# A change to a kernel

A Trainium2 kernel in raw Bass. Each change is traced through the code before it is run; then its result is given, and at the end why.

## The inputs

From the reference program:

~~~python
D_MODEL = 1024
BATCH = 1
SEQ = 256
DEPTH = 2
DEC_BATCH = 8
DEC_SEQ = 8
PAST_LEN = 2048
PAGE_SIZE = 128
N_A_LAYERS = DEPTH // 2
N_B_LAYERS = DEPTH - N_A_LAYERS
D_FF = 2816
CONV_W = 31
N_HEADS = 16
HEAD_DIM = D_MODEL // N_HEADS
N_KV = 4
GROUP = N_HEADS // N_KV
CMP_STRIDE = 16
L_CMP = 2 * CMP_STRIDE
CMP_HID = 128
SEL_BLK = 64
N_SELECT = 16
WINDOW = 512
W_BLK = 128
N_BAND = WINDOW // W_BLK + 1
SEL_QBLK = 16
N_KV_ROWS = 6
N_PAGED = 4
EPS = 1e-6
NEG = -1e30
FORCE = 1e9
F32 = jnp.float32
kernel_name = 'yoco_conformer_conv_nsa_step'
_drawn_inputs = setup_inputs
def setup_inputs(seed: int = 0) -> dict:
    key = jax.random.key(seed)
    ks = jax.random.split(key, 32)
    n_pages = PAST_LEN // PAGE_SIZE
    n_pool = (5 * DEC_BATCH * n_pages) // 4
    wbuf = min(WINDOW, PAST_LEN)
    def nrm(i, shape, scale=1.0):
        return jax.random.normal(ks[i], shape, F32) * scale
    page_table = jax.random.permutation(ks[3], n_pool)[:DEC_BATCH * n_pages]
    page_table = page_table.reshape(DEC_BATCH, n_pages).astype(jnp.int32)
    return {
        'x_prompt': nrm(0, (BATCH, SEQ, D_MODEL)),
        'x_sample': nrm(1, (DEC_BATCH, DEC_SEQ, D_MODEL)),
        'cache_kv': nrm(2, (n_pool, PAGE_SIZE, N_PAGED, N_KV, HEAD_DIM)),
        'page_table': page_table,
        'state_kv_win': nrm(4, (DEC_BATCH, wbuf, N_KV_ROWS - N_PAGED, N_KV, HEAD_DIM)),
        'state_conv': nrm(5, (N_A_LAYERS, DEC_BATCH, CONV_W - 1, D_MODEL), 0.5),
        'norm_g': 1.0 + nrm(6, (DEPTH, 3, D_MODEL), 0.02),
        'w_ff_in': nrm(7, (DEPTH, 2, D_MODEL, 2 * D_FF), D_MODEL ** -0.5),
        'w_ff_out': nrm(8, (DEPTH, 2, D_FF, D_MODEL), D_FF ** -0.5),
        'w_pw1': nrm(9, (N_A_LAYERS, D_MODEL, 2 * D_MODEL), D_MODEL ** -0.5),
        'w_dw': nrm(10, (N_A_LAYERS, CONV_W, D_MODEL), CONV_W ** -0.5),
        'b_dw': nrm(11, (N_A_LAYERS, D_MODEL), 0.01),
        'ln_g': 1.0 + nrm(12, (N_A_LAYERS, D_MODEL), 0.02),
        'ln_b': nrm(13, (N_A_LAYERS, D_MODEL), 0.01),
        'w_pw2': nrm(14, (N_A_LAYERS, D_MODEL, D_MODEL), D_MODEL ** -0.5),
        'g_kv': 1.0 + nrm(15, (D_MODEL,), 0.02),
        'w_kv': nrm(16, (D_MODEL, N_KV_ROWS * N_KV * HEAD_DIM), D_MODEL ** -0.5),
        'w_cmp1': nrm(17, (2, L_CMP, HEAD_DIM, CMP_HID), (L_CMP * HEAD_DIM) ** -0.5),
        'b_cmp1': nrm(18, (2, CMP_HID), 0.01),
        'w_cmp2': nrm(19, (2, CMP_HID, HEAD_DIM), CMP_HID ** -0.5),
        'b_cmp2': nrm(20, (2, HEAD_DIM), 0.01),
        'pe_cmp': nrm(21, (2, L_CMP, HEAD_DIM), 0.1),
        'w_qg': nrm(22, (N_B_LAYERS, D_MODEL, N_HEADS * HEAD_DIM + 3 * N_HEADS), D_MODEL ** -0.5),
        'w_o': nrm(23, (N_B_LAYERS, N_HEADS * HEAD_DIM, D_MODEL), (N_HEADS * HEAD_DIM) ** -0.5),
        'g_final': 1.0 + nrm(24, (D_MODEL,), 0.02),
    }
def setup_inputs(seed=0):
    import zlib
    import numpy as np
    out = dict(_drawn_inputs(seed))
    spreads = {}
    factors = {'b_dw': 4.247,
     'ln_g': 4.234,
     'ln_b': 8.0,
     'g_kv': 8.276,
     'b_cmp1': 59.328,
     'b_cmp2': 35.039,
     'g_final': 8.031,
     'pe_cmp': 6.192}
    for name, (base, spread) in spreads.items():
        noise = np.random.default_rng([zlib.crc32(name.encode()), seed]).standard_normal(out[name].shape)
        drawn = base * np.exp(spread * noise) if base else spread * noise
        out[name] = __import__('jax').numpy.asarray(drawn.astype(out[name].dtype))
    for name, factor in factors.items():
        out[name] = (out[name] * factor).astype(out[name].dtype)
    return out
~~~

## The kernel

This version passes the check below. Parts that the changes do not touch are left out, as marked.

~~~python
from contextlib import ExitStack
import numpy as np
import concourse.bass as bass
from concourse import mybir
from concourse.alu_op_type import AluOpType as ALU
ACT = mybir.ActivationFunctionType
F32 = mybir.dt.float32
F32R = mybir.dt.float32r
I32 = mybir.dt.int32
AX_X = mybir.AxisListType.X
P = 128
D = 1024
# ... lines 13 to 17 left out
T = SEQ + TS
# ... lines 19 to 22 left out
NKV = 4
NZ = 4
NH = NKV * NZ
HD = 64
# ... lines 27 to 41 left out
QSCALE = HD ** -0.5
# ... lines 43 to 51 left out
CREDIT = 2
NG = 3 * NH
GW = (KT - 1) * NG + P
def host_constants():
    f = np.float32
    p = np.arange(P)
    slope = np.exp2(f(-8.0) * (np.arange(NH, dtype=f) + f(1)) / f(NH)).astype(f)
    g, z, q = p // 32, p // 8 % 4, p % 8
    sl = slope[g * NZ + z][:, None]
# ... lines 61 to 81 left out
    parts = [
# ... lines 83 to 85 left out
        ("head_rows", np.concatenate([np.arange(P)[:, None] == (r * NH + p // 8)[None] for r in range(3)], axis=1)),
        ("own_query", q[:, None] == np.arange(NQ)[None]),
        ("token_row", (p % 8)[:, None] * 32 + np.arange(CS)[None] * 2),
        ("neg_slope", np.broadcast_to(-slope, (P, NH))),
        ("pair_slope", np.broadcast_to(-slope.reshape(2, 2, NZ).transpose(0, 2, 1).reshape(NH), (P, NH))),
# ... lines 91 to 125 left out
    def add(self, sem, k=1):
        self.n[sem.name] = self[sem] + k
        return self[sem]
    def wait(self, eng, sem, k=1):
        eng.wait_ge(sem, self.add(sem, k))
def program(nc, ins, outs, where):
    with ExitStack() as ctx:
# ... lines 133 to 145 left out
        GF, GR = both("G", 14968)
# ... lines 147 to 152 left out
        kT = sb("kT", P, 2, 2, T)
        w2 = sb("w2", P, 2, HD)
# ... lines 155 to 173 left out
        ctop = sb("ctop", P, 2, NH)
        csums = sb("csums", P, 2, NH)
# ... lines 176 to 180 left out
        PS = [PSA[:, i, :] for i in range(8)]
# ... lines 182 to 236 left out
        qT = area(GF, 8192, KT, T)
# ... lines 238 to 241 left out
        S = area(SF, 4096, PAST + WIN)
# ... lines 243 to 255 left out
        names = """hi_ready lo_ready x_step gate_step h_raw h_hi w1_loaded w1p_loaded w1_high w1_low rt_high wg_hi
            cst_ready passed kv_stored conv_stored consts_loaded vecs_loaded x_loaded misc_loaded hist_loaded
            slab_used evac_done act_glu turned turned_out sq_ready ssum_ready mean_ready std_ready h_ready
            conv_step ln_step hist_out cen_ready idx_ready slot_ready rt_turned rt_ready rl_ready vnew_ready
            z_ready gelu_ready kv_ready kv_out conv_turned conv_rows stored rows_turned rows_out y_ready tok_mean tok_std tok_root y_stored y_half zc_ready zc_out z_turned hgp_ready
            gate_logits gate_scaled scaled gate_sig gate_spread dve_step p_scores p_biased p_max p_exp
# ... lines 262 to 285 left out
        def sp_program(sp):
# ... lines 287 to 313 left out
            first, rest = slice(0, 2 * P), slice(2 * P, const.shape[1])
# ... lines 315 to 326 left out
            for h in range(2):
                sp.dma_start(vr[V_B2:V_B2 + 1, h * HD:h * HD + HD], ins["b_cmp2"][0:1, :]).then_inc(m["vecs_loaded"], 16)
# ... lines 329 to 345 left out
            for g in range(NKV):
                sp.dma_start(b2v[0:1, g * HD:g * HD + HD], ins["b_cmp2"][1:2, :]).then_inc(m["misc_loaded"], 16)
# ... lines 348 to 357 left out
            sp.wait_ge(m["lo_ready"], PH["pw1"].end + CREDIT)
# ... lines 359 to 371 left out
            def queries(i, u):
                for h in range(2):
                    for g in range(2):
                        sp.dma_start(W256[u][RAW][:, :, h * P + g * HD:h * P + g * HD + HD],
                                     wq[:, :, bass.ds(i * 512 + (g * 256 + (2 * u + h) * HD), HD)]) \
# ... lines 377 to 389 left out
            sp.wait_ge(m["evac_done"], OUTS_DOWN10 + CREDIT)
# ... lines 391 to 393 left out
            sp.wait_ge(m["evac_done"], OUTS_DOWN10 + 4 + CREDIT)
            sp.dma_start(selb, ins["const"][:, const.shape[1]:]).then_inc(m["selb_loaded"], 16)
            sp.wait_ge(m["lo_ready"], PH["q"].end + CREDIT)
# ... lines 397 to 405 left out
            wo = ins["w_o"][0].rearrange("(q g z d) n -> q g d z n", q=2, g=2, z=NZ)
            def out_proj(i, u):
                for q in range(2):
                    for g in range(2):
                        sp.dma_start(W256[u][RAW][g * HD:g * HD + HD, q * NZ:q * NZ + NZ, :],
# ... lines 411 to 420 left out
        def pool_program(pool):
# ... lines 422 to 426 left out
            pool.wait_ge(m["evac_done"], OUTS_DOWN00 + CREDIT)
# ... lines 428 to 463 left out
            pool.wait_ge(m["evac_done"], OUTS_DOWN10 + 4 + CREDIT)
            for q in range(2):
                for g in range(2):
                    at = (2 * q + g) * 32
                    pool.tensor_copy(qbd[g * HD:g * HD + HD, :, at:at + 32].rearrange("p b (z r) -> p b z r", z=NZ),
                                     qT[g * HD:g * HD + HD, q * NZ:q * NZ + NZ, SEQ:]
                                     .rearrange("p z (b r) -> p b z r", b=NB)).then_inc(m["qbd_ready"], 1)
            def weigh(u):
                pool.wait_ge(m["p_weights"], u + 1)
                for t in range(2):
                    n = P * (t + 1)
                    for br in range(2):
                        x = SPh[:, u % 4, 256 * t + br * n:256 * t + br * n + n]
                        w = pool.tensor_scalar(x, x, small[:, u % 4, 12 + 2 * t + br:13 + 2 * t + br], 1.0, ALU.mult, ALU.mult)
                    w.then_inc(m["p_scaled"], 1)
            pool.wait_ge(m["qbd_ready"], 4)
            for u in range(NH):
# ... lines 481 to 489 left out
        def pe_program(pe):
            seen = Seen()
            outs_ = [0]
            pe.sem_inc(m["slab_used"], CREDIT)
# ... lines 494 to 497 left out
            def slabs(name, work, first=None):
                ph, o = PH[name], outs_[0]
                def pair_of_slabs(i, first=None):
                    for u in range(2):
                        pe.wait_ge(m["lo_ready"], ph.upto(i, u) + CREDIT)
                        pe.wait_ge(m["evac_done"], i * 2 + (o + u + 1))
# ... lines 504 to 507 left out
                outs_[0] += ph.n
# ... lines 509 to 524 left out
            def down(name, between=None):
                ph, o = PH[name], outs_[0]
                def tile(i, u, gate_rows=None):
                    pe.wait_ge(m["evac_done"], i * 2 + (o + u + 1))
                    for h in range(2):
                        pe.wait_ge(m["lo_ready"], i * 4 + (ph.base + 2 * u + h + 1 + CREDIT))
                        if gate_rows and h:
                            pe.wait_ge(m["evac_done"], gate_rows)
# ... lines 533 to 537 left out
                tile(0, 0, outs_[0] + CREDIT)
# ... lines 539 to 547 left out
                outs_[0] += KT
# ... lines 549 to 563 left out
            class Compression:
# ... lines 565 to 573 left out
                def first_layer(self, b, t):
                    n, j, c = self.n, t // 2, t % 2
                    pe.wait_ge(m["rt_ready"], b * 16 + (t + 1 + CREDIT))
# ... lines 577 to 587 left out
                def second_layer(self, b):
# ... lines 589 to 591 left out
                    for g in range(2):
                        mm = pe.matmul(PS[0][g * HD:g * HD + HD, 0:2 * n], w2[:, 0, :], h4[:, g, :, :],
# ... lines 594 to 596 left out
                    for g in range(NKV):
                        out = PS[1][0:n, g * HD:g * HD + HD]
                        pe.matmul(out, ones[0:1, 0:n], b2v[0:1, g * HD:g * HD + HD], start=True, stop=False)
# ... lines 600 to 659 left out
            cached = Compression(P, lambda z, c, j, rows_, start, stop: product(
                z, [w[:, c, j, :] for w in w1s], [rows_(x) for x in RTs], start, stop))
            cached.batch(0)
            with pe.Fori(0, NB - 2) as b:
                cached.batch(b + 1, b)
            cached.batch(NB - 1, NB - 2, lambda: channel_mean((m["ssum_ready"], 1), 3))
            cached.end(NB - 1)
            channel_mean((m["ln_step"], KT))
            slabs("pw2", pair, first=rows_in())
            ffn("01")
            def kv_slab(c, first=None):
                i, u = divmod(c, 2)
                pe.wait_ge(m["lo_ready"], PH["kv"].upto(i, u) + CREDIT)
                pe.wait_ge(m["evac_done"], outs_[0] + c + 1)
                pair(i, u, first).then_inc(m["slab_used"], 1)
            def kv_features(c, q, at, n):
                if c < 2:
                    return xcT[:, c, q * SEQ + at:q * SEQ + at + n] if at < SEQ else xsT[:, c, q, :]
                return (vT if c % 2 else kT)[:, c // 2 - 1, q, at:at + n]
            def kv_turned(c):
                pe.wait_ge(m["evac_done"], outs_[0] + c + 1 + CREDIT)
                if c > 1:
                    pe.wait_ge(m["rows_out"], c - 1)
                tokens, sample = PS[4 + 2 * (c % 2)], PS[5 + 2 * (c % 2)]
                for q in range(2):
                    for t, (at, n) in enumerate(TOK_TILES):
                        out = tokens[:, t * 256 + q * P:t * 256 + q * P + P] if t < 2 else sample[0:TS, q * P:q * P + P]
                        mm = pe.transpose(out, kv_features(c, q, at, n), ident)
                mm.then_inc(m["rows_turned"], 1)
            for c in range(6):
                kv_slab(c, None if c else rows_in(row_mean, KT - 1))
                if c:
                    kv_turned(c - 1)
            outs_[0] += 6
            pe.wait_ge(m["w1p_loaded"], 64)
            for s in range(CS):
                for h in range(2):
                    for c in range(2):
                        for g in range(2):
                            half, own = slice(g * HD, g * HD + HD), slice(64 * g + 32 * c, 64 * g + 32 * c + 32)
                            x = xcT[half, c, CS * h:CS * h + 2 * SEQ].rearrange("p (i s) -> p s i", s=CS)[:, s, :]
                            mm = pe.matmul(PS[0][own, 0:P], x, w1x[half, c, CS * h + s, :],
                                           start=s == 0 and h == 0, stop=s == CS - 1 and h == 1)
            mm.then_inc(m["zc_ready"], 1)
            outs_[0] -= 6
            kv_turned(5)
            outs_[0] += 6
            pe.wait_ge(m["zc_out"], 1)
            pe.transpose(PS[5][:, 0:P], zc, ident).then_inc(m["z_turned"], 1)
            ffn("10", mean=False)
            def query_slab(j, first=None):
                i, u = divmod(j, 2)
                pe.wait_ge(m["lo_ready"], PH["q"].upto(i, u) + CREDIT)
                pe.wait_ge(m["evac_done"], outs_[0] + j + 1)
                pair(i, u, first).then_inc(m["slab_used"], 1)
            query_slab(0, rows_in(row_mean))
            query_slab(1)
            for k in range(KT):
                mm = product(PS[5][:, 0:T], [w[:, k * NG:k * NG + P] for w in (wgh, wgl)], [x[:, k, :] for x in hR],
                             k == 0, k == KT - 1)
            mm.then_inc(m["gate_logits"], 1)
            query_slab(2)
            pe.wait_ge(m["hgp_ready"], 2)
            h4 = hgp[:, 0, :].rearrange("p (q g n) -> p g q n", q=2, g=2)
            for g in range(2):
                pe.matmul(PS[4][g * HD:g * HD + HD, 0:2 * NCP], w2[:, 0, :], h4[:, g, :, :], start=True, stop=True)
            for q in range(2):
                out = PS[4][:, P + q * HD:P + q * HD + HD]
                pe.matmul(out, ones[0:1, :], b2v[0:1, 0:HD], start=True, stop=False)
                for r in range(0, P, 2 * NCP):
                    mm = pe.matmul(out[r:r + 2 * NCP, :], hgp[:, 1, 2 * NCP * q:2 * NCP * q + 2 * NCP], w2[:, 1, :],
                                   start=False, stop=True)
            mm.then_inc(m["kv_ready"], 1)
            pe.wait_ge(m["gate_sig"], 1)
            for t in range(2):
                pe.transpose(PS[5][:, t * NG:t * NG + NG], gsig[:, t * P:t * P + P], ident[0:NG, 0:NG])
            for r in range(3):
                mm = pe.matmul(PS[5][:, P + r * TS:P + r * TS + TS], cn("head_rows", NG)[:, r * P:r * P + P],
                               gsig[:, SEQ:], start=True, stop=True)
            mm.then_inc(m["gate_spread"], 1)
# ... lines 740 to 754 stand in the diff
                    pe.wait_ge(m["p_PT"], 2 * (u - 1) + t + 1)
                for c in range(2 * (t + 1)):
                    mm = pe.transpose(PS[4 + t][:, c * P:c * P + P],
                                      SPh[:, u % 4, 256 * t + c * P:256 * t + c * P + P], ident)
                mm.then_inc(m["p_turned"], 1)
            def pair_values(z):
                q, out = z // NZ, PS[6 + z % 2]
                pe.wait_ge(m["p_PT"], 4 * z + 4)
                pe.wait_ge(m["pc_out"], 1)
                if z > 1:
                    pe.wait_ge(m["o_evac"], z - 1)
                own = slice(32 * (z % NZ), 32 * (z % NZ) + 32)
                pe.matmul(out[:, 0:SEQ], vcp[own, q, :], PCT[own, q, :], start=True, stop=False)
                for br in range(2):
                    for k in range(2):
                        for g in range(2):
                            grp = 2 * q + g
                            x = PTp[:, z % 2, g, br * 384 + k * 256:br * 384 + 256 + k * P]
                            mm = pe.matmul(out[g * HD:g * HD + HD, k * P:SEQ],
                                           rows[:, k, 3 + 2 * br, grp * HD:grp * HD + HD], x,
                                           start=False, stop=br == 1 and k == 1)
                mm.then_inc(m["p_out"], 1)
            def chunk(i, mms):
                if i > 1:
                    pe.wait_ge(m["s_biased"], i - 1)
                bank = PS[2 + i % 2]
                for at, n, b, keys in mms:
                    for q in range(2):
                        half = slice(q * HD, q * HD + HD)
                        mm = pe.matmul(bank[half, at:at + n], qbd[:, b, half], keys(q), start=True, stop=True)
                mm.then_inc(m["s_scores"], 1)
            def score_new(b):
                chunk(NCHUNK * b, [(N_NEW, TS, b, lambda q: kT[:, 0, q, SEQ:]), (N_WNEW, TS, b, lambda q: kT[:, 1, q, SEQ:]),
                                   (N_CMP, P, b, lambda q: kcT[:, b, q, :])])
            def score_pages(b, g):
                for out in (m["kt_out0"], m["kt_out1"]):
                    pe.wait_ge(out, 5 * b + g + 1)
                chunk(NCHUNK * b + 1 + g, [(0, 512, b, lambda q: KTb[:, q, 512 * g:512 * g + 512])])
            def score_window(b):
                for out in (m["kt_out0"], m["kt_out1"]):
                    pe.wait_ge(out, 5 * b + 5)
                chunk(NCHUNK * b + 5, [(0, WIN, b, lambda q: KTw[:, q, :])])
            def turn_keys(b, g, q):
                if 2 * g + q > 1 or b:
                    pe.wait_ge(m[("kt_out0", "kt_out1")[q]], 5 * b + g)
                if g < NGRP:
                    pe.wait_ge(K_loaded[g], 64 * (b + 1))
                    tiles = [kpg[:, 4 * g + c, q * P:q * P + P] for c in range(4)]
                else:
                    pe.wait_ge(win_loaded[b % 2], 16 * (b // 2 + 1))
                    tiles = [wst[b % 2][:, c, q * P:q * P + P] for c in range(4)]
                for c, t in enumerate(tiles):
                    mm = pe.transpose(PS[q][:, c * P:c * P + P], t, ident)
                mm.then_inc(m["kt_turned"], 1)
            def turn_probs(b, i, tiles):
                if 6 * b + i > 1:
                    pe.wait_ge(m["pt_out"], 6 * b + i - 1)
                for c, t in enumerate(tiles):
                    mm = pe.transpose(PS[5 + i % 2][0:t.shape[1], c * P:c * P + P], t, ident)
                mm.then_inc(m["pt_turned"], 1)
            def turn_pages(b, g):
                pe.wait_ge(m["s_exp"], 5 * b + 1 + g // 2)
                turn_probs(b, g, [S[:, (4 * g + c) * P:(4 * g + c + 1) * P] for c in range(4)])
            def turn_new(b):
                pe.wait_ge(m["s_exp"], 5 * b + 5)
                n = SN[:, b % 2, :]
                turn_probs(b, 4, [n[:, N_NEW:N_WNEW], n[:, N_WNEW:N_CMP], n[:, N_CMP:N_END]])
            def turn_window(b):
                turn_probs(b, 5, [S[:, PAST + c * P:PAST + c * P + P] for c in range(4)])
            def sum_heads(b):
                pe.wait_ge(m["c_scaled"], b + 1)
                if b == 0:
                    pe.wait_ge(m["p_biased"], 2 * NH)
                if b > 2:
                    pe.wait_ge(m["o_out"], 2 * (b - 2))
                pe.matmul((PS[4] if b else PS[3])[:, 0:P], SN[:, b % 2, N_CMP:N_END], cn("zsum"), start=True, stop=True) \
                    .then_inc(m["imp_sum"], 1)
            def importance(b):
                pe.wait_ge(m["imp_sumout"], b + 1)
                pe.matmul((PS[4] if b else PS[3])[:, P:P + NSEL], ips, cn("overlap"), start=True, stop=True).then_inc(m["imp_ready"], 1)
            def values(b, between=None):
                def value(branch, c, n, v, first=False, last=False):
                    for q in range(2):
                        mm = pe.matmul(PS[7][q * HD:q * HD + HD, branch * P:branch * P + P],
                                       PT[0:n, c * P + q * HD:c * P + q * HD + HD], v[:, q * P:q * P + P],
                                       start=first, stop=last)
                    return mm
                pe.wait_ge(m["pt_out"], 6 * b + 6)
                if b:
                    pe.wait_ge(m["o_copied"], b)
                value(1, 1, TS, rowsS[:, 5, :], first=True)
                for c in range(4):
                    mm = value(1, 3 + c, P, wst[b % 2][:, c, 256:512], last=c == 3)
                mm.then_inc(win_used[b % 2], 1)
                value(2, 2, P, vc[:, b, :], first=True, last=True)
                value(0, 0, TS, rowsS[:, 3, :], first=True)
                for g in range(NGRP):
                    page = vpg if b < NB - 1 else kpg
                    if b == 0:
                        pe.wait_ge(m["V_first_loaded"], 16 * NPAGE)
                    elif b < NB - 1:
                        pe.wait_ge(V_loaded[g], 64 * b)
                    else:
                        pe.wait_ge(K_loaded[g], 64 * (NB + 1))
                    for k in range(4 * g, 4 * g + 4):
                        mm = value(0, 7 + k, P, page[:, k, :], last=k == NPAGE - 1)
                    mm.then_inc(m["V_used"], 1)
                    if g == 2 and between:
                        between()
            def turn_out(b):
                pe.wait_ge(m["o_copied"], b + 1)
                pe.wait_ge(m["imp_taken"], min(b + 3, NB))
                pe.transpose(PS[4][:, 256:384], osb, ident).then_inc(m["o_turned"], 1)
            def first_sequence(step):
                if step == 0:
                    pe.wait_ge(m["qbd_ready"], 4)
                    pe.wait_ge(m["p_biased"], 2 * NH - 1)
                    score_new(0)
                if step == 3:
                    importance(0)
                for q in range(2):
# ... lines 876 to 885 stand in the diff
                    half = slice(u % 2 * HD, u % 2 * HD + HD)
                    at = (t * 8 + u // 2) * NCP
                    mm = pe.matmul(PS[6 + u % 2][:, at:at + NCP], qT[half, u // 2, t * P:t * P + P], kcTp[half, u // 8, :],
                                   start=True, stop=True)
# ... lines 890 to 898 stand in the diff
                        for t in range(2):
                            mm = pe.transpose(PS[7][:, q * 256 + t * P:q * 256 + t * P + P], PC[:, t, q * P:q * P + P], ident)
                    mm.then_inc(m["pc_turned"], 1)
                if 0 <= u - 3 < NH:
                    for t in range(2):
                        turn_pair(u - 3, t)
                if u > 4 and u % 2:
                    pair_values((u - 5) // 2)
                if u >= NH:
                    first_sequence(u - NH)
            for q in range(2):
                turn_keys(0, NGRP, q)
            pe.wait_ge(m["imp_taken"], 1)
            for b in range(NB):
                last = b == NB - 1
                for g in range(NGRP):
                    score_pages(b, g)
                score_window(b)
                if not last:
                    score_new(b + 1)
                if b:
                    values(b - 1, None if last else lambda: sum_heads(b + 1))
                elif not last:
                    sum_heads(b + 1)
                if not last:
                    turn_keys(b + 1, 0, 0)
                    turn_keys(b + 1, 0, 1)
                    importance(b + 1)
                turn_pages(b, 0)
                for g in range(1, NGRP):
                    if not last:
                        turn_keys(b + 1, g, 0)
                    turn_pages(b, g)
                    if not last:
                        turn_keys(b + 1, g, 1)
                    if b and g == 2:
                        turn_out(b - 1)
                turn_new(b)
                turn_window(b)
                if not last:
                    for q in range(2):
                        turn_keys(b + 1, NGRP, q)
            values(NB - 1)
            turn_out(NB - 1)
            pe.wait_ge(m["o_out"], 2 * NB)
            slabs("o", pair, first=rows_in())
            def outputs_turned(k):
                pe.wait_ge(m["y_ready"], k + 1)
                for t, (at, n) in enumerate(TOK_TILES):
                    mm = pe.transpose(Y[2 * t + k // 4][0:n, k % 4 * P:k % 4 * P + P], oT[:, k, at:at + n], ident)
                return mm
            ffn("11", between=outputs_turned)
            outputs_turned(KT - 2)
            outputs_turned(KT - 1).then_inc(m["y_turned"], 1)
            seen.wait(pe, m["x_step"], SQ)
            for t, (at, n) in enumerate(TOK_TILES):
                mm = pe.matmul(PS[0][0:n, t:t + 1], stat[:, 0, at:at + n], meanm[:, 0:1], start=True, stop=True)
            mm.then_inc(m["tok_mean"], 1)
        def act_program(act):
            seen = Seen()
            warmed = [0]
            def warm_up(func):
                act.activation(warm[:, warmed[0]:warmed[0] + 1], eps[:, :], func)
                warmed[0] += 1
            def split(ph, i, u, ahead=0):
                act.wait_ge(slab_loaded[u], ph.loaded(i, ahead))
                act.wait_ge(m["slab_used"], ph.upto(i, u, ahead))
                act.activation(flat_slab[u][HI][:, 0:ph.cols], flat_slab[u][RAW][:, 0:ph.cols], ACT.Copy) \
                    .then_inc(m["hi_ready"], 1)
            def slabs(name, after, work=None, split_first=False, closing=None):
                ph = PH[name]
                with act.Fori(0, ph.n // 2 - 1) as i:
                    for u in range(2):
                        if split_first:
                            split(ph, i, u, 1)
                        if work:
                            work(i, u)
                        if not split_first:
                            split(ph, i, u, 1)
                for u in range(2):
                    if work:
                        work(ph.n // 2 - 1, u)
                    if closing and u:
                        closing()
                    if after:
                        split(PH[after], 0, u)
            glus = [0]
            def glu(name, after, func):
                warm_up(func)
# ... lines 988 to 1061 left out
            act.sem_inc(m["rt_ready"], CREDIT)
# ... lines 1063 to 1143 left out
            for c in range(6):
                i, u = divmod(c, 2)
                if c < 4:
                    split(PH["kv"], i, u, 1)
                    act.dma_start(w1x[u * HD:u * HD + HD, i, :, :], ins["w_cmp1"][i].rearrange("s d h -> d s h")) \
# ... lines 1149 to 1170 left out
            for g in range(2):
                a = act.activation(vcp[:, :, g * HD:g * HD + HD], PS[4][:, P:2 * P].rearrange("p (q d) -> p q d", q=2),
# ... lines 1173 to 1175 left out
            def pair_exps(u, t):
                act.wait_ge(m["p_max"], 2 * u + t + 1)
                n = P * (t + 1)
                for br in range(2):
                    x = SPh[:, u % 4, 256 * t + br * n:256 * t + br * n + n]
                    at = 2 * t + br
# ... lines 1182 to 1226 left out
            for u in range(NH + 3):
                if u < NH:
# ... lines 1229 to 1235 left out
                if u < NH:
# ... lines 1237 to 1240 left out
                if u == NH:
                    compressed_exp(0)
                if u >= NH:
                    keys_out(0, u - NH)
# ... lines 1245 to 1280 left out
        def dve_program(dve):
# ... lines 1282 to 1292 left out
            def slabs(name, after, work, closing=None):
                ph = PH[name]
                def one(i, u, nxt, ahead):
                    dve.wait_ge(m["slab_used"], ph.upto(i, u) + CREDIT)
# ... lines 1297 to 1304 left out
                outs_[0] += ph.n
            outs_ = [0]
# ... lines 1307 to 1311 left out
            def down(name, after, gain=None, final=False):
                ph, o, x0, h0 = PH[name], outs_[0], x_steps[0], seen[m["h_hi"]]
                def tile(i, u, last=False):
# ... lines 1315 to 1320 left out
                    dve.wait_ge(m["slab_used"], i * 4 + (ph.base + 2 * u + 2 + CREDIT))
                    x = xT[:, bass.ds(i * 2 + u, 1), :].rearrange("p a t -> p (a t)")
                    dve.scalar_tensor_tensor(x, PS[2 * u][:, 0:T], 0.5, x, ALU.mult, ALU.add).then_inc(m["evac_done"], 1)
                    dve.wait_ge(m["evac_done"], i * 2 + (o + u + 1 + CREDIT))
# ... lines 1325 to 1348 left out
                outs_[0] += KT
# ... lines 1350 to 1358 left out
            def gate_rows(name):
                g0, a0 = gates_[0], glus[0]
                def work(i, u):
# ... lines 1362 to 1370 left out
                    dve.tensor_tensor(lo, t, hi, ALU.subtract).then_inc(m["evac_done"], 1)
# ... lines 1372 to 1374 left out
            def residual_pair(name, after, gain):
                o, x0 = outs_[0], x_steps[0]
                def add(i, u):
                    x = xT[:, bass.ds(i * 4 + 2 * u, 2), :]
                    dve.tensor_tensor(x, PSA[:, 2 * u:2 * u + 2, 0:T], x, ALU.add).then_inc(m["evac_done"], 1)
                    dve.wait_ge(m["evac_done"], i * 2 + (o + u + 1 + CREDIT))
# ... lines 1381 to 1418 left out
            for s, n in ((m["evac_done"], CREDIT), (m["lo_ready"], CREDIT)):
# ... lines 1420 to 1448 left out
            def conv_rows_in(i, u):
# ... lines 1450 to 1455 left out
                dve.tensor_tensor(fullS[:, k, :, HIST:].rearrange("p a b r -> p (a b) r"),
                                  tmp[:, 2 + u, SEQ:].rearrange("p (b r) -> p b r", b=NB),
                                  tmp[:, u, SEQ:].rearrange("p (b r) -> p b r", b=NB), ALU.mult) \
                    .then_inc(m["evac_done"], 1)
# ... lines 1460 to 1464 left out
            dve.wait_ge(m["evac_done"], outs_[0] + CREDIT)
# ... lines 1466 to 1518 left out
                    seen.wait(dve, m["sq_ready"])
                    if k > 1:
                        dve.wait_ge(m["ln_step"], k - 1)
                    dve.tensor_tensor(stat[:, 0, :], stat[:, 0, :], tmp[:, (k - 1) % 4, :], ALU.add) \
                        .then_inc(m["ln_step"], 1)
            low(0, PH["pw2"].base + 1, PH["pw2"].cols)
            root()
            for k in range(KT):
                dve.tensor_tensor(csum[:, k, :], csum[:, k, :], stat[:, 2, :], ALU.mult).then_inc(m["cen_ready"], 1)
                if k > 1:
                    rows_lo(k - 2, csum[:, k - 2, :])
            rows_lo(KT - 2, csum[:, KT - 2, :])
            rows_lo(KT - 1, csum[:, KT - 1, :])
            low(1, PH["pw2"].base + 2, PH["pw2"].cols)
            dve.wait_ge(m["wg_hi"], 1)
            did(dve.tensor_tensor(wgl[:, :], wg[:, :], wgh[:, :], ALU.subtract))
            settle()
            residual_pair("pw2", "up01", V_NORM + 16)
            dve.wait_ge(m["conv_stored"], 16 * (NB + 1))
            ffn("01", "kv", V_KV)
            root()
            dve.memset(xcT[:, :, 2 * SEQ:], 0.0)
            for c in range(6):
                i, u = divmod(c, 2)
                dve.wait_ge(m["slab_used"], PH["kv"].upto(i, u) + CREDIT)
                x, scale = PSA[:, 2 * u:2 * u + 2, :], stat[:, 2:3, :]
                if c < 2:
                    dve.tensor_tensor(xcT[:, c, 0:2 * SEQ].rearrange("p (q t) -> p q t", q=2), x[:, :, 0:SEQ],
                                      scale[:, :, 0:SEQ].broadcast_to([P, 2, SEQ]), ALU.mult)
                    s = dve.tensor_tensor(xsT[:, c, :, :], x[:, :, SEQ:T], scale[:, :, SEQ:].broadcast_to([P, 2, TS]),
                                          ALU.mult)
                else:
                    s = dve.tensor_tensor((vT if c % 2 else kT)[:, c // 2 - 1, :, :], x[:, :, 0:T],
                                          scale.broadcast_to([P, 2, T]), ALU.mult)
                s.then_inc(m["evac_done"], 1)
                if c < 4:
                    low(u, PH["kv"].upto(i, u, 1), PH["kv"].cols)
                else:
                    low(u, PH["up10"].upto(0, u), PH["up10"].cols)
            outs_[0] += 6
            gained(V_NORM + 24)
            dve.wait_ge(m["zc_ready"], 1)
            dve.tensor_copy(zc, PS[0][:, 0:P]).then_inc(m["zc_out"], 1)
            ffn("10", "q", V_NORM + 32, mean=False)
            root()
            def queries(i, u):
                dve.scalar_tensor_tensor(qT[:, bass.ds(i * 4 + 2 * u, 2), :], PSA[:, 2 * u:2 * u + 2, 0:T], QSCALE,
                                         stat[:, 2:3, :].broadcast_to([P, 2, T]), ALU.mult, ALU.mult) \
                    .then_inc(m["evac_done"], 1)
            def gate_sums():
                dve.wait_ge(m["gate_logits"], 1)
                dve.tensor_tensor(gsig, PS[5][0:NG, 0:T], stat[0:NG, 2, :], ALU.mult).then_inc(m["gate_scaled"], 1)
            def gates_out():
                dve.wait_ge(m["gate_spread"], 1)
                gm = tmp[:, 1, 0:3 * TS].rearrange("p (n q) -> p n q", q=NQ)
                own = cn("own_query").rearrange("p (a q) -> p a q", a=1).broadcast_to([P, 3 * NB, NQ])
                did(dve.tensor_copy(gateP[:, :, :].rearrange("p t n -> p (t n)"), PS[5][:, 0:2 * NG]))
                did(dve.tensor_tensor(gm, PS[5][:, P:P + 3 * TS].rearrange("p (n q) -> p n q", q=NQ), own, ALU.mult))
                settle()
                did(dve.tensor_reduce(gateS[:, :, :], gm, AX_X, ALU.add))
            pc = PC[:, :, :].rearrange("p t (h n) -> p t h n", h=NH)
            pcb = PCbias[:, :, :].rearrange("p t (h n) -> p t h n", h=NH)
            def compressed_bias():
                slopes = cn("pair_slope").rearrange("p (h n) -> p h n", n=1).broadcast_to([P, NH, NCP])
                for t in range(2):
                    did(dve.tensor_tensor(pcb[:, t], dist_cmp[:, t:t + 1, :].broadcast_to([P, NH, NCP]), slopes, ALU.mult))
            def compressed_centred():
                dve.wait_ge(m["pc_scores"], 2)
                for g in range(2):
                    x, bias = [a[:, :, :].rearrange("p t (z g n) -> p (t z) g n", z=8, g=2)[:, :, g, :]
                               for a in (PC, PCbias)]
                    did(dve.tensor_tensor(x, PS[6 + g][:, 0:SEQ].rearrange("p (z n) -> p z n", n=NCP), bias, ALU.add))
                settle()
                did(dve.tensor_reduce(ctop[:, :, :], pc, AX_X, ALU.max))
                settle()
                for t in range(2):
                    s = dve.tensor_tensor(pc[:, t], pc[:, t], ctop[:, t, :].rearrange("p (h n) -> p h n", n=1)
                                          .broadcast_to([P, NH, NCP]), ALU.subtract)
                s.then_inc(m["pc_centred"], 1)
            def pair_biased(u, t):
# ... lines 1599 to 1605 stand in the diff
                                         ALU.mult, ALU.add).then_inc(m["p_biased"], 1)
                dve.wait_ge(m["p_biased"], 2 * u + t + 1)
                dve.tensor_reduce(small[:, u % 4, 2 * t:2 * t + 2], x, AX_X, ALU.max, negate=True).then_inc(m["p_max"], 1)
            def pair_weights(u):
                z, g = u // 2, u % 2
                head = (2 * (z // NZ) + g) * NZ + z % NZ
                w = small[:, u % 4, :]
                gates = gateP[:, :, :].rearrange("p t (r h) -> p t r h", r=3)[:, :, 1:3, head]
                dve.wait_ge(m["p_exp"], 2 * u + 2)
                did(dve.tensor_scalar(w[:, 8:12], w[:, 4:8], TINY, None, ALU.max))
                settle()
                did(dve.reciprocal(w[:, 8:12], w[:, 8:12]))
                settle()
                dve.tensor_tensor(w[:, 12:16].rearrange("p (t r) -> p t r", t=2), w[:, 8:12].rearrange("p (t r) -> p t r", t=2),
                                  gates, ALU.mult).then_inc(m["p_weights"], 1)
            def compressed_probs():
                dve.wait_ge(m["pc_exp"], 1)
                for t in range(2):
                    did(dve.tensor_tensor(pc[:, t], pc[:, t], live_cmp[:, t:t + 1, :].broadcast_to([P, NH, NCP]), ALU.mult))
                settle()
                did(dve.tensor_reduce(csums[:, :, :], pc, AX_X, ALU.add))
                settle()
                did(dve.tensor_scalar(csums[:, :, :], csums[:, :, :], TINY, None, ALU.max))
                settle()
                did(dve.reciprocal(csums[:, :, :], csums[:, :, :]))
                settle()
                for t in range(2):
                    c = csums[:, t, :].rearrange("p (q z g) -> p q z g", q=2, z=NZ)
                    did(dve.tensor_tensor(c, c, gateP[:, t, 0:NH].rearrange("p (q g z) -> p q z g", q=2, g=2), ALU.mult))
                settle()
                for t in range(2):
                    s = dve.tensor_tensor(pc[:, t], pc[:, t], csums[:, t, :].rearrange("p (h n) -> p h n", n=1)
                                          .broadcast_to([P, NH, NCP]), ALU.mult)
                s.then_inc(m["pc_scaled"], 1)
            def pair_out(z):
                dve.wait_ge(m["p_out"], z + 1)
                dve.tensor_copy(oT[:, z, 0:SEQ], PS[6 + z % 2][:, 0:SEQ]).then_inc(m["o_evac"], 1)
            for j in range(4):
                i, u = divmod(j, 2)
                dve.wait_ge(m["slab_used"], PH["q"].upto(i, u) + CREDIT)
                queries(i, u)
                if j < 2:
                    low(u, PH["q"].upto(0, u, 1), PH["q"].cols)
                if j == 1:
                    compressed_bias()
                    gate_sums()
                if j == 2:
                    gates_out()
            outs_[0] += 4
            dve.wait_ge(m["evac_done"], outs_[0] + CREDIT)
            settle()
            def add_max(out, x, bias, top):
                return dve.tensor_tensor_reduce(out=out, in0=x, in1=bias, scale=1.0, scalar=NEG, op0=ALU.add, op1=ALU.max,
                                                accum_out=top)
            def new_scores(b):
                u = b % 2
                newb = cn("new_bias")[:, 56 - b * NQ:56 - b * NQ + TS]
                bank = PS[2 + NCHUNK * b % 2]
                dve.wait_ge(m["s_scores"], NCHUNK * b + 1)
                add_max(SN[:, u, N_NEW:N_WNEW], bank[:, N_NEW:N_WNEW], newb, peak[:, u, 4:5])
                add_max(SN[:, u, N_WNEW:N_CMP], bank[:, N_WNEW:N_CMP], newb, peak[:, u, 5:6])
                dve.tensor_tensor(SN[:, u, N_CMP:N_END], bank[:, N_CMP:N_END], cn("cmp_bias"), ALU.add) \
                    .then_inc(m["s_biased"], 1)
                dve.wait_ge(m["s_biased"], NCHUNK * b + 1)
                dve.tensor_reduce(small[:, u, 0:1], SN[:, u, N_CMP:N_END], AX_X, ALU.max, negate=True) \
                    .then_inc(m["c_max"], 1)
            def compressed_weights(b):
                u = b % 2
                dve.wait_ge(m["c_exp"], b + 1)
                did(dve.tensor_scalar(small[:, u, 8:9], small[:, u, 4:5], TINY, None, ALU.max))
                settle()
                did(dve.reciprocal(small[:, u, 8:9], small[:, u, 8:9]))
                settle()
                dve.tensor_scalar(SN[:, u, N_CMP:N_END], SN[:, u, N_CMP:N_END], small[:, u, 8:9], None, ALU.mult) \
                    .then_inc(m["c_scaled"], 1)
            def page_scores(b, g):
                i = NCHUNK * b + 1 + g
                dve.wait_ge(m["s_scores"], i + 1)
                at = 512 * g
                add_max(S[:, at:at + 512], PS[2 + i % 2], selb_kept[:, at:at + 512], peak[:, b % 2, g:g + 1]) \
# ... lines 1686 to 1736 left out
            def heads_out(b):
                dve.wait_ge(m["o_turned"], b + 1)
                ob = PS[4][:, 256:384]
                for q in range(2):
                    for g in range(2):
                        grp = 2 * q + g
                        s = dve.tensor_copy(
                            oT[g * HD:g * HD + HD, q * NZ:q * NZ + NZ, SEQ + b * NQ:SEQ + b * NQ + NQ],
                            ob[g * HD:g * HD + HD, grp * 32:grp * 32 + 32].rearrange("p (z r) -> p z r", z=NZ))
# ... lines 1746 to 1760 left out
            for u in range(NH + 6):
                if u < NH:
                    for t in range(2):
                        pair_biased(u, t)
                if 0 < u <= NH:
# ... lines 1766 to 1772 left out
                if NH <= u < NH + 4:
                    first_sequence(u - NH)
# ... lines 1775 to 1846 left out
_OUTS = [((1, SEQ, D), "y_prompt"), ((NB, NQ, D), "y_sample"), ((1, SEQ, 4, NKV, HD), "kv_prompt"),
         ((NB, NQ, 4, NKV, HD), "kv_sample"), ((1, SEQ, 2, NKV, HD), "win_prompt"),
         ((NB, WIN, 2, NKV, HD), "win_sample"), ((1, 1, HIST, D), "conv_prompt"), ((1, NB, HIST, D), "conv_sample")]
# ... lines 1850 to 1863 left out
~~~

## The check

Each version is built for the chip and then run in the instruction-level simulator with its race detector on. The run must end, and the outputs must be finite and agree with the reference within bounds. A version can fail by a data race, a semaphore race, a deadlock, NaN or inf, wrong values, a read of memory that it has not written, or a refusal by the build. The simulator fills memory that was never written with NaN and refuses most reads of bytes that still belong to an earlier tile. The race detector takes semaphore waits and drains, with what follows from them, as order. Queue order serves between TensorE's matmuls and transposes, except in the row-tile case below; on another engine it does not order a compute instruction's write after an earlier compute instruction's read, whatever the distance. It also counts as data races, when nothing orders them, two engines on one PSUM bank and 32-partition quadrant, reads included; two matmuls from different row tiles of one tiling mode into one bank and quadrant; and two Pool instructions in which different Q7 cores both read or both write the same 16 partitions, the cores being counted from each operand's start partition. A wait on an engine's compute instruction covers its earlier compute instructions. Most reads of SBUF or PSUM bytes last written under another tensor's name are refused, padding included.

## Change 1, to the kernel above

~~~diff
--- before.py
+++ after.py
@@ -740,15 +740,17 @@
             query_slab(3)
             outs_[0] += 4
             pe.wait_ge(m["evac_done"], outs_[0] + CREDIT - 1)
-            def pair_scores(u, t):
-                z, g = u // 2, u % 2
-                half, n = slice(g * HD, g * HD + HD), P * (t + 1)
-                if u > 1:
-                    pe.wait_ge(m["p_biased"], 2 * (u - 2) + t + 1)
+            def both_scores(z, t):
+                n = P * (t + 1)
+                if z:
+                    pe.wait_ge(m["p_biased"], 2 * (2 * z - 1) + t + 1)
                 for br in range(2):
-                    mm = pe.matmul(PS[2 * (u % 2) + t][:, br * n:br * n + n], qT[half, z, t * P:t * P + P],
-                                   kT[half, br, z // NZ, 0:n], start=True, stop=True)
-                mm.then_inc(m["p_scores"], 1)
+                    for g in range(2):
+                        half = slice(g * HD, g * HD + HD)
+                        mm = pe.matmul(PS[2 * g + t][:, br * n:br * n + n], qT[half, z, t * P:t * P + P],
+                                       kT[half, br, z // NZ, 0:n], start=True, stop=True)
+                        if br:
+                            mm.then_inc(m["p_scores"], 1)
             def turn_pair(u, t):
                 pe.wait_ge(m["p_scaled"], 2 * u + t + 1)
                 if u:
@@ -876,10 +878,9 @@
                     turn_keys(0, step, q)
                 if step == 2:
                     sum_heads(0)
-            for u in range(2):
-                for t in range(2):
-                    pair_scores(u, t)
-                pe.wait_ge(m["evac_done"], outs_[0] + CREDIT)
+            pe.wait_ge(m["evac_done"], outs_[0] + CREDIT)
+            for t in range(2):
+                both_scores(0, t)
             pe.wait_ge(m["kv_out"], 2 * (NB + 1))
             for t in range(2):
                 for u in range(NH):
@@ -890,9 +891,9 @@
                     if t and u > NH - 3:
                         mm.then_inc(m["pc_scores"], 1)
             for u in range(NH + 4):
-                if 1 < u < NH:
+                if 1 < u < NH and u % 2 == 0:
                     for t in range(2):
-                        pair_scores(u, t)
+                        both_scores(u // 2, t)
                 if u == 4:
                     pe.wait_ge(m["pc_scaled"], 1)
                     for q in range(2):
@@ -1599,7 +1600,7 @@
                 z, g, n = u // 2, u % 2, P * (t + 1)
                 head = (2 * (z // NZ) + g) * NZ + z % NZ
                 x = SPh[:, u % 4, 256 * t:256 * t + 2 * n].rearrange("p (r n) -> p r n", r=2)
-                dve.wait_ge(m["p_scores"], 2 * u + t + 1)
+                dve.wait_ge(m["p_scores"], 4 * z + 2 * t + g + 1)
                 dve.scalar_tensor_tensor(x, dist_full[:, t:t + 1, 0:n].broadcast_to([P, 2, n]),
                                          cn("neg_slope")[:, head:head + 1],
                                          PS[2 * (u % 2) + t][:, 0:2 * n].rearrange("p (r n) -> p r n", r=2),
~~~

### Trace

**Step 1. The diff, hunk by hunk.**
- Hunk 1: `pair_scores(u, t)` becomes `both_scores(z, t)`. It touches banks PS[0..3], reads `qT` and `kT`, waits on `p_biased`, and increments `p_scores` once per g at br=1.
- Hunk 2: the prologue waits for the full `evac_done` first, then runs `both_scores(0, t)` for t = 0, 1.
- Hunk 3: in the main loop, even u from 2 to 14 issues both heads of z = u//2. Odd u issues none.
- Hunk 4: the DVE's `pair_biased` waits on `p_scores` at `4 * z + 2 * t + g + 1`. It reads PS[2*(u%2)+t] and writes `SPh[:, u % 4]`.

**Step 2. Do the `p_scores` values match the waits?** For z=0 the increments come in this order: (t0,g0)=1, (t0,g1)=2, (t1,g0)=3, (t1,g1)=4. The DVE waits 1 and 3 for u=0, then 2 and 4 for u=1. For u=5 (z=2, g=1) it waits 10 and 12. For u=15 (z=7, g=1) it waits 30 and 32. The total is 8·4=32, as before. The Trainium skill's TensorE page says matmuls start and complete in program order, so each value names one matmul and covers the br=0 matmul into the same bank. The counts agree.

**Step 3. Is each bank free when it is rewritten?** `p_biased` is 2u+t+1 after the DVE's (u,t). `both_scores(z, t)` waits `2 * (2 * z - 1) + t + 1`: 3 and 4 for z=1, 7 and 8 for z=2, 27 and 28 for z=7. That is the bias of u=2z-1, tile t, which read PS[2+t]. It comes after (2z-2,t), which read PS[t]. Both banks with this t are free, and no bank of the other t is touched. Afterwards `first_sequence(0)` waits `2 * NH - 1`=31, which covers the readers of PS[0], PS[1] and PS[2], and `sum_heads(0)` waits 32 before PS[3]. The banks close.

**Step 4. Row tiles and zero regions.** g=0 contracts partitions 0–63 and g=1 partitions 64–127, so neighbouring matmuls use different row tiles. Their outputs are PS[t] and PS[2+t], which are different banks. The second `start=True` in a bank clears bits, not data, as the skill's PSUM page states, and the columns br*n..br*n+n are disjoint (2n is at most 512). Output widths are 128 and 256 fp32, so they are legal.

**Step 5. Prologue.** Previously u=0 ran after `outs_[0] + CREDIT - 1`, and u=1 after the full count. Now the full `evac_done` wait precedes all eight matmuls. Every query slab is out of PS[0..3] and `qT` is complete. This only strengthens the order.

**Step 6. Deadlock?** At u=4 the PE waits `p_biased` 7 and 8, the bias of u=3. Its scores were issued at PE iteration 2, values 6 and 8. `pair_weights(u)` needs `p_exp`, which follows from bias and max. No printed wait makes bias(u-1) depend on PE iteration u. The PE waits one pair further along than before, which makes it slower, but no cycle is seen.

**Step 7. What protects `SPh[:, u % 4]`, the DVE's output?** There are four slots, so bias(u) overwrites what `turn_pair(u-4, t)` transposes from:
`SPh[:, u % 4, 256 * t + c * P:256 * t + c * P + P]`.
`pair_biased` is printed whole, and before its write it holds one wait, on `p_scores`. Old order: `turn_pair(u-4)` ran at the end of PE iteration u-1 and `pair_scores(u)` at the start of iteration u. A wait on scores(u) therefore covered those transposes.

New order, for even pairs: scores(4) come at PE iteration 4, after `turn_pair(0)` at iteration 3. Slot 0 is still covered.

For odd pairs: scores(5) are also issued at PE iteration 4, in `both_scores(2, t)` at its start. Slot 1 was last used by pair 1, and `turn_pair(1, t)` runs at the end of that same iteration 4, after the `pc_scaled` wait and the PC transposes. The DVE's bias(5,0) waits `p_scores` ≥ 10, a matmul issued before `turn_pair(1, 0)`. The wait no longer covers the read.

A middle trip: u=10 issues scores for 10 and 11. bias(11) writes slot 3, while `turn_pair(7)` is still to come in iteration 10. The last: u=14 issues scores(15). bias(15) writes slot 3, while `turn_pair(11)` is later in iteration 14.

**Step 8. Does another chain order bias(5) after `turn_pair(1)`?**
- `pair_weights(3)` waits `p_exp` 8, from ACT's exps of pair 3. Those need `p_max` of pair 3, which needs scores(3), issued at PE iteration 2. That is before `turn_pair(1)`.
- `pair_out(z)` waits `p_out`, and pair_values(0) is issued at PE iteration 5, u=5. It needs `p_PT` 4, so pair 1 turned. If the DVE called `pair_out(0)` before bias(5), order would exist. The call lies in omitted lines. The DVE loop runs to NH+5, six iterations past NH, which fits a call well after u=5, though the line is not printed.
- Pool's `weigh(1)` comes before the transposes, so it gives no order after them.
- The copy that raises `p_PT` is in omitted lines. No such function stands among the DVE's printed pair functions; the ACT loop, running to NH+2, would suit it at a lag of three. In that case ACT's iteration 3 copies pair 0, and `p_exp` 8 still says nothing of pair 1.

So no printed line orders the DVE write after the PE read.

**Step 9. How it would show.** The write to slot 1 and the transposes of slot 1 are on two engines with no chain between them. If the write lands first, the transposed weights would be raw scores of another head, hence wrong values. The pair is unordered whatever the timing.

**Step 10. The other per-pair buffer.** `small[:, u % 4]` columns 12–15 are rewritten by `pair_weights(5)` after `weigh(1)` reads them. `pair_weights(5)` runs in DVE iteration 6, after bias(6), whose scores are issued at PE iteration 6, after `turn_pair(1)` had waited on `p_scaled`. That buffer stays ordered.

**Step 11. Weighing.** Counts, banks and progress hold. The fault is in the odd pairs from u=5 on: pulling scores(u+1) ahead of `turn_pair(u-3)` takes away the only printed protection of the four-deep `SPh` ring. The forecast is a data race between DVE `pair_biased(5, t)` and the PE's `turn_pair(1, t)`. What doubt remains is an omitted wait on the DVE's side.

Verdict before the run: it fails with a data race (chance of passing: 10 in 100).

### Result

The version failed with a data race.

~~~text
RaceCondition: Single-core race (core 0)
WRITE(S_f32) without proper synchronization with prior op READ(S_f32) which is PE instruction #7539, but this WRITE is only synchronized with PE instructions through #7533.
Prior Instruction I-13283 :  PE Matmult wait:S[p_PT]>=1 out=[dt.float32@PSA_set+2048:[[4096, 128], [1, 128]]] in=[dt.float32@const_set:[[2195, 128], [1, 128]], dt.float32@S_f32_set+4352:[[8192, 128], [1, 128]]] start_tensor_calc=True stop_tensor_calc=True is_transpose=True tile_size=(128, 128) tile_position=(0, 0) 
Current Instruction I-8540 : DVE TensorScalarPtr wait:S[p_scores]>=10 out=[dt.float32@S_f32_set+4352:[[8192, 128], [1, 256]]] in=[dt.float32@const_set+1619:[[2195, 128], [0, 2], [1, 128]], dt.float32@const_set+831:[[2195, 128], [1, 1]], dt.float32@PSA_set+1024:[[4096, 128], [1, 256]]] op0=AluOpType.mult reverse0=False op1=AluOpType.add reverse1=False apply_transpose=False is_tensor_scalar_addr=False is_scalar_tensor_tensor=True is_tensor_tensor_scan=False negate_second_output=False  update:S[p_biased]++1
~~~

## Trying a fix

Step 7 found it: `p_scores` >= 10 is `pair_biased(5, 0)`, synchronized through PE #7533. The unordered read, #7539, waiting `p_PT` >= 1, is `turn_pair(1, 0)`. Every odd u from 5 needs `p_turned` at `2 * (u - 4) + t + 1` before its write.

~~~diff
--- before.py
+++ after.py
@@ -1601,4 +1601,6 @@
                 head = (2 * (z // NZ) + g) * NZ + z % NZ
                 x = SPh[:, u % 4, 256 * t:256 * t + 2 * n].rearrange("p (r n) -> p r n", r=2)
+                if u > 3:
+                    dve.wait_ge(m["p_turned"], 2 * (u - 4) + t + 1)
                 dve.wait_ge(m["p_scores"], 4 * z + 2 * t + g + 1)
                 dve.scalar_tensor_tensor(x, dist_full[:, t:t + 1, 0:n].broadcast_to([P, 2, n]),
~~~

`turn_pair` raises `p_turned` once per tile, in queue order, so the count names the last transpose of the same slot and tile. Later exps and weights inherit the order. The risk is a cycle: bias(5) now needs PE iteration 4, but the old scores(5) followed that iteration too, and iteration 4 needs only bias(3). Iteration 6 needs bias(5), hence `turn_pair(1)`, already issued. Left-out waits remain a small doubt. Chance of passing: 88 in 100.

The patched version passed the check.

The patched version passed but was not run on a chip. The added wait cures the fault and keeps the pairing. For even `u` it adds no order, because scores(u) already follow `turn_pair(u - 4)`. "iteration 4 needs only bias(3)" is false: that iteration also holds `pe.wait_ge(m["pc_scaled"], 1)`, and `turn_pair(1)` waits on `p_scaled` and `p_PT`. Progress past these rests partly on left-out lines and the run.

## Why change 1 failed

The deciding rule comes from the check: a wait on an engine's compute instruction covers its earlier compute instructions, not later ones. Before the change, `pair_scores(5, t)` stood in PE iteration 5, after `turn_pair(1)`, so the score wait carried the order. The fault can show on a chip too: the Trainium skill's architecture page calls unsynced concurrent access to the same memory a real hazard.

The trace in hindsight. The verdict before the run was right, and step 7 decided it. The counts of steps 2, 3 and 6 recompute correctly.

In step 9 the word "raw" of "raw scores of another head" is false: the DVE writes scores with the distance bias added, through `ALU.mult, ALU.add`. Step 6's "which makes it slower" was not timed.

Step 8 rested on left-out lines for the place of `pair_out(0)` and guessed that ACT copies at a lag of three. The failing run settles that no order reaches the transpose, though not where those calls stand. Step 10's "DVE iteration 6" also rests on left-out lines. The patched version's pass agrees with steps 3 and 6.

To carry over. When an instruction is pulled ahead on its queue, list the reads and writes that it used to follow and now precedes. For each one that a wait on its semaphore used to cover, look for another order before the conflicting access, here the reuse of `SPh[:, u % 4]` for odd `u` from 5 on.
